# A change to a kernel

A Trainium2 kernel in Tile for eight cores. Each change is traced through the code before it is run; then its result is given, and at the end why.

## The reference

~~~python
import jax, jax.numpy as jnp
from jax import lax
import numpy as np
D_MODEL = 1024
BATCH = 1
SEQ = 1024
DEPTH = 1
CHUNK = 64
N_META = 16
Q_BLOCK = 128
EPS = 1e-6
NEG_INF = -1e30
ROPE_BASE = 10000.0
FOX_HEADS = 8
FOX_HEAD_DIM = D_MODEL // (2 * FOX_HEADS)
FOX_WIDTH = FOX_HEADS * FOX_HEAD_DIM
MLA_HEADS = 8
MLA_NOPE_DIM = 64
MLA_ROPE_DIM = 32
MLA_V_DIM = D_MODEL // (2 * MLA_HEADS)
MLA_Q_RANK = D_MODEL // 4
MLA_KV_RANK = D_MODEL // 8
MLA_QK_DIM = MLA_NOPE_DIM + MLA_ROPE_DIM
MLA_WIDTH = MLA_HEADS * MLA_V_DIM
D_MIX = FOX_WIDTH + MLA_WIDTH
IN_SPLITS = (FOX_WIDTH, FOX_WIDTH, FOX_WIDTH, FOX_HEADS, FOX_WIDTH,
             MLA_Q_RANK, MLA_KV_RANK, MLA_ROPE_DIM, MLA_WIDTH)
D_IN = sum(IN_SPLITS)
kernel_name = "hybrid_fox_mla_parallel_heads"
def _rmsnorm(x, g):
    xf = x.astype(jnp.float32)
    r = lax.rsqrt(jnp.mean(xf * xf, axis=-1, keepdims=True) + EPS)
    return (xf * r * g.astype(jnp.float32)).astype(x.dtype)
def _rope(x, cos, sin):
    half = x.shape[-1] // 2
    x1, x2 = x[..., :half], x[..., half:]
    c, s = cos[None, :, None, :], sin[None, :, None, :]
    return jnp.concatenate([x1 * c - x2 * s, x1 * s + x2 * c], axis=-1)
def _chunk_id(p):
    return jnp.where(p < N_META, 0, 1 + (p - N_META) // CHUNK)
def _chunk_end(p):
    if p < N_META:
        return N_META
    return N_META + ((p - N_META) // CHUNK + 1) * CHUNK
def _block_sweep(q, k, v, scale, key_end, mask_and_bias):
    L = q.shape[1]
    outs = []
    for q0 in range(0, L, Q_BLOCK):
        kend = key_end(q0)
        s = jnp.einsum('bqhd,bkhd->bhqk', q[:, q0:q0 + Q_BLOCK], k[:, :kend]).astype(jnp.float32) * scale
        s = mask_and_bias(s, q0, kend)
        p = jax.nn.softmax(s, axis=-1).astype(v.dtype)
        outs.append(jnp.einsum('bhqk,bkhd->bqhd', p, v[:, :kend]))
    return jnp.concatenate(outs, axis=1)
def _layer(x, norm_pre, norm_post, w_in, b_f, q_norm, w_uq, kv_norm, w_ukv, w_out, cos, sin):
    B, L, _ = x.shape
    h = _rmsnorm(x, norm_pre)
    proj = h @ w_in
    (fq, fk, fv, f_logit, f_gate, c_q, c_kv, k_r, m_gate) = jnp.split(
        proj, np.cumsum(IN_SPLITS)[:-1].tolist(), axis=-1)
    fq = fq.reshape(B, L, FOX_HEADS, FOX_HEAD_DIM)
    fk = fk.reshape(B, L, FOX_HEADS, FOX_HEAD_DIM)
    fv = fv.reshape(B, L, FOX_HEADS, FOX_HEAD_DIM)
    log_f = jax.nn.log_sigmoid((f_logit + b_f).astype(jnp.float32))
    cum = jnp.cumsum(log_f, axis=1).transpose(0, 2, 1)
    def fox_mask_bias(s, q0, kend):
        qpos = q0 + jnp.arange(Q_BLOCK)
        kpos = jnp.arange(kend)
        decay = cum[:, :, q0:q0 + Q_BLOCK, None] - cum[:, :, None, :kend]
        return jnp.where(kpos[None, :] <= qpos[:, None], s + decay, NEG_INF)
    fox = _block_sweep(fq, fk, fv, FOX_HEAD_DIM ** -0.5,
                       lambda q0: q0 + Q_BLOCK, fox_mask_bias)
    fox = fox.reshape(B, L, FOX_WIDTH) * jax.nn.silu(f_gate)
    q = (_rmsnorm(c_q, q_norm) @ w_uq).reshape(B, L, MLA_HEADS, MLA_QK_DIM)
    q = jnp.concatenate([q[..., :MLA_NOPE_DIM], _rope(q[..., MLA_NOPE_DIM:], cos, sin)], axis=-1)
    kv = (_rmsnorm(c_kv, kv_norm) @ w_ukv).reshape(B, L, MLA_HEADS, MLA_NOPE_DIM + MLA_V_DIM)
    k_nope, mv = kv[..., :MLA_NOPE_DIM], kv[..., MLA_NOPE_DIM:]
    k_rope = _rope(k_r[:, :, None, :], cos, sin)
    k = jnp.concatenate([k_nope, jnp.broadcast_to(k_rope, (B, L, MLA_HEADS, MLA_ROPE_DIM))], axis=-1)
    def mla_mask(s, q0, kend):
        cq = _chunk_id(q0 + jnp.arange(Q_BLOCK))
        ck = _chunk_id(jnp.arange(kend))
        return jnp.where(ck[None, :] <= cq[:, None], s, NEG_INF)
    mla = _block_sweep(q, k, mv, MLA_QK_DIM ** -0.5,
                       lambda q0: min(L, _chunk_end(q0 + Q_BLOCK - 1)), mla_mask)
    mla = mla.reshape(B, L, MLA_WIDTH) * jax.nn.silu(m_gate)
    y = jnp.concatenate([fox, mla], axis=-1) @ w_out
    return x + _rmsnorm(y, norm_post)
def setup_float32(seed: int = 0) -> dict:
    key = jax.random.key(0)
    ks = jax.random.split(key, 14)
    n = jax.random.normal
    f32 = jnp.float32
    return {
        "x": n(ks[0], (BATCH, SEQ, D_MODEL), f32),
        "meta": n(ks[1], (N_META, D_MODEL), f32),
        "norm_pre": 1.0 + 0.05 * n(ks[2], (DEPTH, D_MODEL), f32),
        "norm_post": 1.0 + 0.05 * n(ks[3], (DEPTH, D_MODEL), f32),
        "w_in": n(ks[4], (DEPTH, D_MODEL, D_IN), f32) * D_MODEL ** -0.5,
        "b_f": 2.0 + 0.5 * n(ks[5], (DEPTH, FOX_HEADS), f32),
        "q_norm": 1.0 + 0.05 * n(ks[6], (DEPTH, MLA_Q_RANK), f32),
        "w_uq": n(ks[7], (DEPTH, MLA_Q_RANK, MLA_HEADS * MLA_QK_DIM), f32) * MLA_Q_RANK ** -0.5,
        "kv_norm": 1.0 + 0.05 * n(ks[8], (DEPTH, MLA_KV_RANK), f32),
        "w_ukv": n(ks[9], (DEPTH, MLA_KV_RANK, MLA_HEADS * (MLA_NOPE_DIM + MLA_V_DIM)), f32) * MLA_KV_RANK ** -0.5,
        "w_out": n(ks[10], (DEPTH, D_MIX, D_MODEL), f32) * D_MIX ** -0.5,
    }
def reference_float32(x, meta, norm_pre, norm_post, w_in, b_f, q_norm, w_uq, kv_norm, w_ukv, w_out):
    B, S, D = x.shape
    L = S + N_META
    Lp = ((L + Q_BLOCK - 1) // Q_BLOCK) * Q_BLOCK
    h = jnp.concatenate([
        jnp.broadcast_to(meta.astype(x.dtype)[None], (B, N_META, D)),
        x,
        jnp.zeros((B, Lp - L, D), x.dtype)], axis=1)
    pos = jnp.arange(Lp, dtype=jnp.float32)
    inv_freq = ROPE_BASE ** (-jnp.arange(0, MLA_ROPE_DIM, 2, dtype=jnp.float32) / MLA_ROPE_DIM)
    ang = pos[:, None] * inv_freq[None, :]
    cos, sin = jnp.cos(ang).astype(x.dtype), jnp.sin(ang).astype(x.dtype)
    for l in range(DEPTH):
        h = _layer(h, norm_pre[l], norm_post[l], w_in[l], b_f[l], q_norm[l], w_uq[l],
                   kv_norm[l], w_ukv[l], w_out[l], cos, sin)
    return h[:, N_META:N_META + S]
_drawn_inputs = setup_float32
def setup_float32(seed=0):
    import zlib
    import numpy as np
    out = dict(_drawn_inputs(seed))
    spreads = {}
    factors = {'q_norm': 5.054, 'kv_norm': 3.14}
    for name, (base, spread) in spreads.items():
        noise = np.random.default_rng([zlib.crc32(name.encode()), seed]).standard_normal(out[name].shape)
        drawn = base * np.exp(spread * noise) if base else spread * noise
        out[name] = __import__('jax').numpy.asarray(drawn.astype(out[name].dtype))
    for name, factor in factors.items():
        out[name] = (out[name] * factor).astype(out[name].dtype)
    return out
def setup_inputs():
    return {k: jnp.asarray(v).astype(jnp.bfloat16) for k, v in setup_float32(0).items()}
def reference(**inputs):
    out = reference_float32(**{k: v.astype(jnp.float32) for k, v in inputs.items()})
    return jax.tree.map(lambda v: v.astype(jnp.bfloat16), out)
~~~

## The kernel

This version passes the check below. Parts that the changes do not touch are left out, as marked.

~~~python
import numpy as np
import ml_dtypes
from concourse import mybir
import concourse.bass as bass
from concourse.masks import make_identity
BF = mybir.dt.bfloat16
F32 = mybir.dt.float32
A = mybir.AluOpType
AF = mybir.ActivationFunctionType
X = mybir.AxisListType.X
PSUM = bass.MemoryType.PSUM
NEG = -1e30
# ... lines 13 to 15 left out
def _consts():
# ... lines 17 to 25 left out
    cb = np.concatenate([triS, triT, mlaS, mlaT, upper, group, metacol], axis=1).astype(bf)
# ... lines 27 to 29 left out
    rope = np.concatenate([np.cos(ang), np.sin(ang)], axis=1).astype(np.float32)
    return cb, rope
def kernel(tc, ins, outs):
    nc = tc.nc
    cb_np, rope_np = _consts()
    ALL = [list(range(8))]
# ... lines 36 to 38 left out
    with tc.tile_pool(name="sb", bufs=1) as pool, \
            tc.tile_pool(name="rot", bufs=3) as rot, \
            tc.tile_pool(name="pp", bufs=1, space=PSUM) as pp, \
            tc.manual_schedule():
        def bank(tag, bufs, dt=F32, n=512):
            return pp.tile([128, n], dt, name=tag, tag=tag, bufs=bufs)
        def col(ap, n):
            return ap.rearrange("p (k o) -> p k o", o=1).broadcast_to([128, ap.shape[1], n])
        junkw = pool.tile([128, 512], BF, name="junkw")
        nc.vector.memset(junkw[:].bitcast(F32), 0.0)
        xT = pool.tile([128, 8, 1024], BF, name="xT")
# ... lines 50 to 52 left out
        def load_x(t0, t1):
            nc.sync.dma_start_transpose(out=xT[:, :, 128 * t0:128 * t1], in_=x[128 * t0:128 * t1, :])
# ... lines 55 to 59 left out
        dpid = nc.vector.partition_id()
# ... lines 61 to 63 left out
        def load_w(eng, i, dst, off, n=64):
            eng.dma_start(out=dst, in_=w_in[:, :, bass.ds(i * n + off, n)])
# ... lines 66 to 82 left out
        cb = pool.tile([128, 769], BF, name="cb")
        nc.sync.dma_start(out=cb[:], in_=cb_d[:, :])
        triS, triT, mlaS, mlaT = (cb[:, 128 * n:128 * n + 128] for n in range(4))
        bfb = pool.tile([128, 1], BF, name="bfb")
        nc.sync.dma_start(out=bfb[:], in_=ins["b_f"][0:1, bass.ds(pid, 1)].partition_broadcast(128))
        norms = pool.tile([128, 3], BF, name="norms")
        nc.sync.dma_start(out=norms[:, 0:2], in_=ins["q_norm"][0].rearrange("(k p) -> p k", p=128))
        nc.sync.dma_start(out=norms[:, 2:3], in_=ins["kv_norm"][0].rearrange("(k p) -> p k", p=128))
        rope_d = nc.inline_tensor(rope_np)
        rope_own = pool.tile([128, 32], F32, name="rope_own")
        nc.sync.dma_start(out=rope_own[:], in_=rope_d[bass.ds(pid * 128, 128), :])
# ... lines 94 to 100 left out
        nc.sync.dma_start(out=wukv_own[:], in_=ins["w_ukv"][0][:, bass.ds(pid * 128, 128)])
# ... lines 102 to 104 left out
        def late_loads():
# ... lines 106 to 109 left out
            for g in range(4):
                nc.sync.dma_start(out=gpost[32 * g:32 * g + 32, :],
                                  in_=ins["norm_post"][0, 256 * g:256 * g + 256].partition_broadcast(32))
                nc.sync.dma_start(out=xres[32 * g:32 * g + 32, :, :],
                                  in_=xv[bass.ds(pid * 32, 32), :, 256 * g:256 * g + 256])
        eps = pool.tile([128, 1], F32, name="eps")
        nc.vector.memset(eps[:], EPS)
        onec = pool.tile([128, 1], BF, name="onec")
        nc.vector.memset(onec[:], 1.0)
        one32 = pool.tile([128, 1], F32, name="one32")
        nc.vector.memset(one32[:], 1.0)
        ones9 = pool.tile([128, 9], F32, name="ones9")
        nc.vector.memset(ones9[:], 1.0)
        gps0 = pp.tile([128, 8], BF, name="gps0", tag="C", bufs=1)
        nc.tensor.transpose(gps0[:], g8[:], ident_t[0:8, 0:8])
        gpre = pool.tile([128, 8], BF, name="gpre")
        nc.vector.tensor_copy(gpre[:], gps0[:])
        metaG = pool.tile([128, 8, 128], BF, name="metaG")
        pay = pool.tile([128, 8, 322], BF, name="pay")
        qT = pool.tile([128, 1024], BF, name="qT")
        kT = pool.tile([128, 1152], BF, name="kT")
        nc.gpsimd.memset(qT[64:128, :].bitcast(F32), 0.0)
        nc.gpsimd.memset(kT[64:128, :].bitcast(F32), 0.0)
        nc.gpsimd.memset(qT[64:67, :], 1.0)
        nc.gpsimd.memset(kT[96:97, 0:1040], 1.0)
        V = pool.tile([128, 9, 65], BF, name="V")
        nc.gpsimd.memset(V[:, 0:8, 64:65], 1.0)
        ones32 = pool.tile([128, 128], F32, name="ones32")
        nc.gpsimd.memset(ones32[:], 1.0)
        ones32 = ones32[:]
        mcol = {}
        for h in ("fox", "mla"):
            mcol[h] = pool.tile([128, 8, 3], F32, name=f"mcol_{h}")
            nc.gpsimd.memset(mcol[h][:], -3e38)
        kn = pool.tile([128, 8, 97], BF, name="kn")
        nc.gpsimd.memset(kn[:, :, 96:97], 1.0)
        nc.gpsimd.tensor_tensor(metaG[:], xTm[:], col(gpre[:], 128), A.mult)
# ... lines 147 to 164 stand in the diff
        nc.vector.tensor_tensor(wqk[:, :, 64:128], wqk_raw[:, :, 64:128], col(gpre[:], 64), A.mult)
        def fold_wn(c0, c1):
            nc.vector.tensor_tensor(wn[:, :, c0:c1], wn_raw[:, :, c0:c1], col(gpre[:], c1 - c0), A.mult)
        def warm(n, w=512):
            ps = bank("B", 2)
            for _ in range(n):
                nc.tensor.matmul(ps[:, 0:w], lhsT=junkw[:, 0:128], rhs=junkw[:, 0:w], start=True, stop=True)
        r = pool.tile([128, 9], F32, name="r")
# ... lines 173 to 181 stand in the diff
            return xTm[:] if t == 8 else xT[:, :, 128 * t:128 * t + 128]
        def rstd(dst, src, n):
            nc.scalar.activation(dst, src, AF.Ln, bias=eps[:], scale=1.0 / n)
            nc.scalar.activation(dst, dst, AF.Exp, scale=-0.5)
        sqs, qkb, natb = {}, {}, {}
        def square(t):
            sqs[t] = rot.tile([128, 8, 128], BF, name="sq", tag="sq", bufs=5)
            nc.scalar.activation(sqs[t][:], blk(t), AF.Square)
        def qk_mm(t):
            if t % 2 == 0:
                qkb[t] = bank("A", 3)
            ps, src = qkb[t - t % 2], blk(t)
            for k in range(8):
                nc.tensor.matmul(ps[:, 128 * (t % 2):128 * (t % 2) + 128], lhsT=wqk[:, k, :], rhs=src[:, k, :],
                                 start=(k == 0), stop=(k == 7))
        def ss_mm(t):
            for k in range(8):
                nc.tensor.matmul(ssall[:, t:t + 1], lhsT=sqs[t][:, k, :], rhs=onec[:], start=(k == 0), stop=(k == 7))
        def r_of(t0, n):
            rr = r[:, t0:t0 + n]
            rstd(rr, ssall[:, t0:t0 + n], 1024)
            nc.vector.tensor_copy(rh[:, t0:t0 + n], rr)
# ... lines 204 to 210 stand in the diff
                                 start=(k == 0), stop=(k == 7))
        def rb_mm(t0, n):
            rb = bank("C", 1)
            for u in range(n):
                j = t0 + u
                o = rb[:, 128 * u:128 * u + 128]
                nc.tensor.matmul(o, lhsT=rh[:, j:j + 1].to_broadcast([128, 128]), rhs=ident, start=True, stop=False)
                nc.tensor.matmul(o, lhsT=rl[:, j:j + 1].to_broadcast([128, 128]), rhs=ident, start=False, stop=True)
            nc.scalar.copy(rbs[:, 128 * t0:128 * (t0 + n)], rb[:, 0:128 * n])
        def evac(t0, n):
            c0, w, rr = 128 * t0, 128 * n, r[:, t0:t0 + n]
            src = natb[t0][:, 0:193 * n].rearrange("p (b c) -> p b c", b=n)
            zz = z[:, 0:1] if t0 == 8 else z[:, 1 + t0:1 + t0 + n]
# ... lines 224 to 242 stand in the diff
        ncum = pool.tile([128, 9], F32, name="ncum")
        n3 = pool.tile([128, 9, 3], BF, name="n3")
        def logf():
            nc.vector.tensor_scalar(z[:], z[:], bf32[:, 0:1], None, A.add)
            nc.vector.scalar_tensor_tensor(nz[:], z[:], -1.0, z[:], A.mult, A.min)
            nc.scalar.activation(nz[:], nz[:], AF.Exp)
            nc.scalar.activation(nz[:], nz[:], AF.Ln, bias=one32[:])
            nc.vector.scalar_tensor_tensor(lf[:], z[:], 0.0, nz[:], A.min, A.subtract)
            nc.vector.tensor_tensor(lf[:, 0:1], lf[:, 0:1], mcolmask, A.mult)
            nc.vector.memset(pre[:, 0:1], 0.0)
            nc.vector.tensor_tensor_scan(pre[:, 1:9], ones9[:, 0:8], lf[:, 0:8], 0.0, A.mult, A.add)
        def cum_mm():
          cps = bank("C", 1)
          nc.tensor.matmul(cps[:, 0:9], lhsT=upper, rhs=lf[:], start=True, stop=False)
          nc.tensor.matmul(cps[:, 0:9], lhsT=ones32, rhs=pre[:], start=False, stop=True)
          nc.vector.tensor_scalar(ncum[:], cps[:, 0:9], -1.0, None, A.mult)
          nc.vector.tensor_tensor(ncum[:, 0:1], ncum[:, 0:1], mcolmask, A.mult)
          for s in range(3):
              nc.vector.tensor_copy(n3[:, :, s], ncum[:])
              if s < 2:
                  nc.vector.tensor_tensor(ncum[:], ncum[:], n3[:, :, s], A.subtract)
# ... lines 264 to 270 stand in the diff
                nn = 128 * len(tiles)
                if c == 0:
                    nc.scalar.copy(kT[64:67, 512 * c:512 * c + nn], cr[0:3, 0:nn])
                else:
                    nc.vector.tensor_copy(kT[64:67, 512 * c:512 * c + nn], cr[0:3, 0:nn])
        ownG = pool.tile([128, 8, 128], BF, name="ownG")
        rown = pool.tile([128, 1], F32, name="rown")
        qn = pool.tile([128, 8, 96], BF, name="qn")
        rp = pool.tile([128, 8, 64], F32, name="rp")
        e = pool.tile([128, 8, 322], BF, name="e")
        def rope(dst, src, tab, nh, scl, eng=None):
            eng = eng or nc.vector
            c = tab[:, 0:16].rearrange("p (o f) -> p o f", o=1).broadcast_to([128, nh, 16])
            s = tab[:, 16:32].rearrange("p (o f) -> p o f", o=1).broadcast_to([128, nh, 16])
            tmp = rot.tile([128, nh, 64], F32, name="rp", tag=f"rp{nh}", bufs=2)
            for o, (xs, t) in enumerate((((0, 16), c), ((16, 32), s), ((0, 16), s), ((16, 32), c))):
                if scl is None:
                    eng.tensor_tensor(tmp[:, :, 16 * o:16 * o + 16], src[:, :, xs[0]:xs[1]], t, A.mult)
                else:
                    eng.scalar_tensor_tensor(tmp[:, :, 16 * o:16 * o + 16], src[:, :, xs[0]:xs[1]], scl, t, A.mult, A.mult)
            eng.tensor_tensor(dst[:, :, 0:16], tmp[:, :, 0:16], tmp[:, :, 16:32], A.subtract)
            eng.tensor_tensor(dst[:, :, 16:32], tmp[:, :, 32:48], tmp[:, :, 48:64], A.add)
        latb = {}
        ro, rm = rown[:], r[:, 8:9]
        cl = pool.tile([128, 416], BF, name="cl")
        clm = pool.tile([128, 160], BF, name="clm")
        junk = pool.tile([128, 256], F32, name="junk")
        s2 = pool.tile([128, 3], F32, name="s2")
# ... lines 299 to 317 stand in the diff
            tp = bank("B", 2, BF, 1024)
# ... lines 319 to 327 stand in the diff
                 rope_meta[:], 1, None, nc.gpsimd)
        def mla_q(n):
            qp = bank("A", 3)
            for k in range(2):
# ... lines 332 to 345 stand in the diff
            nc.scalar.activation(knm[:, 0:64], kvm[:, 0:64], AF.Copy, scale=rs2[:, 2:3])
            nc.scalar.activation(Vm[:, 0:64], kvm[:, 64:128], AF.Copy, scale=rs2[:, 2:3])
        def mla_tk():
            tk = bank("B", 2, BF, 1024)
            for hh in range(8):
                nc.tensor.transpose(tk[0:97, 128 * hh:128 * hh + 128], kn[:, hh, :], ident)
            nc.scalar.copy(pay[0:97, :, 128:256], tk[0:97, :].rearrange("p (h c) -> p h c", h=8))
        def mla_tm():
            tm = bank("C", 1, BF, 1024)
            nc.tensor.transpose(tm[0:97, 0:128], knm[:], ident)
            nc.scalar.copy(kTm[0:97, :], tm[0:97, 0:128])
        def mla_tq():
            tq = bank("B", 2, BF, 1024)
            for hh in range(8):
                nc.tensor.transpose(tq[0:96, 128 * hh:128 * hh + 128], qn[:, hh, :], ident)
            nc.vector.tensor_copy(pay[0:96, :, 0:128], tq[0:96, :].rearrange("p (h c) -> p h c", h=8))
        def mla_send():
            with tc.collective(replica_groups=ALL, shared_outs=[e[:]], sems=1) as cc:
                (s0,) = cc.sems
                inc = cc.remote_dma_broadcast_einops(e[:], pay[:], remote_sem=s0, rearrange="R P S F -> S P R F")
                cc.wait_inc(s0, inc, acquire=[e[:]])
        def q_of(h, i, rows):
            return qT[0:rows, 128 * i:128 * i + 128] if h == "fox" else e[0:rows, i, 0:128]
        def k_of(h, j, rows):
            if h == "fox":
                return kT[0:rows, 128 * j:128 * j + 128]
            return kTm[0:rows, :] if j == 8 else e[0:rows, j, 128:256]
        def v_of(h, j):
            if h == "fox":
                return V[:, j, :]
            return Vm[:] if j == 8 else e[:, j, 256:321]
        def kspan(h, j0, j1, rows):
            if h == "fox":
                return kT[0:rows, 128 * j0:128 * j1].rearrange("p (j c) -> p j c", c=128)
            return e[0:rows, j0:j1, 128:256]
        def max_meta(h):
            ps = bank("B", 2)
            for i in range(8):
                nc.tensor.matmul(ps[:, 16 * i:16 * i + 16], lhsT=q_of(h, i, 128), rhs=k_of(h, 8, 128)[:, 0:16],
                                 start=True, stop=True)
            nc.vector.tensor_reduce(mcol[h][:, :, 2], ps[:, 0:128].rearrange("p (i c) -> p i c", i=8), axis=X, op=A.max)
        def max_block(h, i):
            for c in range(i // 4 + 1):
                j0, j1 = 4 * c, min(i + 1, 4 * c + 4)
                n = 128 * (j1 - j0)
                ps = bank("B", 2)
                last = j1 == i + 1
                nc.tensor.matmul(ps[:, 0:n], lhsT=q_of(h, i, 128), rhs=kspan(h, j0, j1, 128), start=True, stop=not last)
# ... lines 394 to 426 stand in the diff
                if j == 8:
                    Obank[h, i] = bank("O", 2)[:, 0:65]
                nc.tensor.matmul(Obank[h, i], lhsT=P[:, 128 * u:128 * u + 128], rhs=v_of(h, j),
                                 start=(j == 8), stop=(j == i))
                if j == i:
                    finish_block(h, i)
        def soft_group(grp):
            ps = bank("A", 3)
            for u, (h, i, j) in enumerate(grp):
                o = ps[:, 128 * u:128 * u + 128]
                diag = j == i
                nc.tensor.matmul(o, lhsT=k_of(h, j, 128), rhs=q_of(h, i, 128), start=True, stop=not diag)
                if diag:
                    nc.tensor.matmul(o, lhsT=ident, rhs=triT if h == "fox" else mlaT, start=False, stop=True)
            P = rot.tile([128, 512], BF, name="P", tag="P", bufs=4)
            n = 128 * len(grp)
            nc.scalar.activation(P[:, 0:n], ps[:, 0:n], AF.Exp, scale=1.0 if grp[0][0] == "fox" else 96.0 ** -0.5)
            pend.append((P, grp))
            if len(pend) > 2:
                flush()
        def groups(h, i0, i1):
            tiles = [(h, i, j) for i in range(i0, i1) for j in [8] + list(range(i + 1))]
            return [tiles[n:n + 4] for n in range(0, len(tiles), 4)]
        yw = outs[0][0]
        def piece(p):
            tp2 = bank("B", 2, BF, 1024)
            for u in range(2):
                nc.tensor.transpose(tp2[:, 128 * u:128 * u + 128], mix[:, 2 * p + u, :], ident)
            mt = rot.tile([128, 8, 32], BF, name="mt", tag="mt", bufs=2)
            nc.vector.tensor_copy(mt[:].rearrange("p s f -> p (s f)"), tp2[:, 0:256])
            em = rot.tile([128, 8, 32], BF, name="em", tag="em", bufs=2)
            with tc.collective(replica_groups=ALL, shared_outs=[em[:]], sems=1) as cc:
                (s0,) = cc.sems
                inc = cc.remote_dma_broadcast_einops(em[:], mt[:], remote_sem=s0, rearrange="R P S F -> S P R F")
                cc.wait_inc(s0, inc, acquire=[em[:]])
            return em
        def outproj(p, em):
            yp = bank("A", 3)
            for rr_ in range(8):
                for g in range(4):
                    nc.tensor.matmul(yp[32 * g:32 * g + 32, 0:256], lhsT=em[:, rr_, :], rhs=wout[:, rr_, 256 * g:256 * g + 256],
                                     start=(rr_ == 0), stop=(rr_ == 7), tile_position=(0, 32 * g))
            js = rot.tile([128, 256], F32, name="js", tag="js", bufs=2)
            s1 = rot.tile([128, 1], F32, name="s1", tag="s1", bufs=2)
            nc.scalar.activation(js[:], yp[:, 0:256], AF.Square, accum_out=s1[:])
            gps = bank("C", 1)
            nc.tensor.matmul(gps[:, 0:1], lhsT=group, rhs=s1[:], start=True, stop=True)
            r1 = rot.tile([128, 1], F32, name="r1", tag="r1", bufs=2)
            rstd(r1[:], gps[:, 0:1], 1024)
            t1 = rot.tile([128, 256], F32, name="t1", tag="t1", bufs=2)
            nc.vector.scalar_tensor_tensor(t1[:], yp[:, 0:256], r1[:, 0:1], gpost[:], A.mult, A.mult)
            yo = rot.tile([128, 256], BF, name="yo", tag="yo", bufs=2)
            nc.vector.tensor_tensor(yo[:], t1[:], xres[:, p, :], A.add)
            yg = rot.tile([128, 8, 256], BF, name="yg", tag="yg", bufs=2)
            with tc.collective(replica_groups=ALL, shared_outs=[yg[:]], sems=1) as cc:
                (s0,) = cc.sems
                inc = cc.remote_dma_broadcast_einops(yg[:], yo[:], remote_sem=s0, repeat="R p f -> S p R f")
                cc.wait_inc(s0, inc, acquire=[yg[:]])
            for g in range(4):
                dst = yw[256 * p:256 * p + 256, 256 * g:256 * g + 256].rearrange("(r t) f -> t r f", r=8)
                nc.sync.dma_start(out=dst, in_=yg[32 * g:32 * g + 32, :, :])
        warm(8)
        square(0)
        qk_mm(0)
        warm(2)
        square(1)
        qk_mm(1)
        ss_mm(0)
# ... lines 495 to 617 stand in the diff
~~~

## The check

Each version is built for the chip and then run in the instruction-level simulator with its race detector on. The run must end, and the outputs must be finite and agree with the reference within bounds. A version can fail by a data race, a semaphore race, a deadlock, NaN or inf, wrong values, a read of memory that it has not written, or a refusal by the build. The simulator fills memory that was never written with NaN and refuses most reads of bytes that still belong to an earlier tile. Tile gives a tile its slot at its first write; tiles of one tag take their slots in the order in which the code first writes them, while other ready work may be reordered; a deadlock over slots is found when the kernel is built.

## Change 1, to the kernel above

~~~diff
--- before.py
+++ after.py
@@ -147,18 +147,19 @@
         nc.gpsimd.memset(pay[:].bitcast(F32), 0.0)
         nc.gpsimd.memset(pay[:, :, 320:321], 1.0)
         upper_t = pool.tile([128, 257], F32, name="upper_t")
-        nc.gpsimd.tensor_copy(upper_t[:], cb[:, 512:769])
         upper, group, mcolmask = upper_t[:, 0:128], upper_t[:, 128:256], upper_t[:, 256:257]
         knm = pool.tile([128, 97], BF, name="knm")
         Vm = pool.tile([128, 65], BF, name="Vm")
         kTm = pool.tile([128, 128], BF, name="kTm")
         nc.gpsimd.memset(kTm[:].bitcast(F32), 0.0)
-        for dst in (V[:, 8, 64:65], knm[:, 96:97], Vm[:, 64:65]):
-            nc.gpsimd.tensor_copy(dst, mcolmask)
         norm32 = pool.tile([128, 3], F32, name="norm32")
-        nc.gpsimd.tensor_copy(norm32[:], norms[:])
         bf32 = pool.tile([128, 1], F32, name="bf32")
-        nc.gpsimd.tensor_copy(bf32[:], bfb[:])
+        def late_setup():
+            nc.gpsimd.tensor_copy(upper_t[:], cb[:, 512:769])
+            for dst in (V[:, 8, 64:65], knm[:, 96:97], Vm[:, 64:65]):
+                nc.gpsimd.tensor_copy(dst, mcolmask)
+            nc.gpsimd.tensor_copy(norm32[:], norms[:])
+            nc.gpsimd.tensor_copy(bf32[:], bfb[:])
         wn = pool.tile([128, 8, 193], BF, name="wn")
         wqk = pool.tile([128, 8, 128], BF, name="wqk")
         nc.vector.scalar_tensor_tensor(wqk[:, :, 0:64], wqk_raw[:, :, 0:64], 0.125, col(gpre[:], 64), A.mult, A.mult)
@@ -173,9 +174,6 @@
         rh = pool.tile([128, 9], BF, name="rh")
         rl = pool.tile([128, 9], BF, name="rl")
         z = pool.tile([128, 9], F32, name="z")
-        gates = pool.tile([128, 8, 128], F32, name="gates")
-        gE = pool.tile([128, 8, 128], F32, name="gE")
-        gs = pool.tile([128, 8, 128], BF, name="gs")
         rbs = pool.tile([128, 1152], F32, name="rbs")
         ssall = bank("O", 2)
         def blk(t):
@@ -204,7 +202,7 @@
             nc.vector.tensor_tensor(rl[:, t0:t0 + n], rr, rh[:, t0:t0 + n], A.subtract)
         def nat_mm(t):
             if t % 2 == 0:
-                natb[t] = bank("B", 2)
+                natb[t] = bank("O", 2) if t == 8 else bank("B", 2)
             ps, src = natb[t - t % 2], blk(t)
             for k in range(8):
                 nc.tensor.matmul(ps[:, 193 * (t % 2):193 * (t % 2) + 193], lhsT=src[:, k, :], rhs=wn[:, k, :],
@@ -224,19 +222,22 @@
             nc.vector.tensor_tensor(zz, src[:, :, 192], rr, A.mult)
             nc.vector.tensor_tensor(V[:, t0:t0 + n, 0:64], src[:, :, 0:64], col(rr, 64), A.mult)
             if t0 < 8:
-                nc.vector.tensor_tensor(gates[:, t0:t0 + n, :], src[:, :, 64:192], col(rr, 128), A.mult)
+                nc.vector.tensor_tensor(gates[t0 // 4][:, t0 % 4:t0 % 4 + n, :], src[:, :, 64:192], col(rr, 128), A.mult)
         def evac_qk(t0, n):
             c0, w = 128 * t0, 128 * n
             if t0 < 8:
                 nc.vector.tensor_tensor(qT[0:64, c0:c0 + w], qkb[t0][0:64, 0:w], rbs[0:64, c0:c0 + w], A.mult)
             nc.vector.tensor_tensor(kT[0:64, c0:c0 + w], qkb[t0][64:128, 0:w], rbs[64:128, c0:c0 + w], A.mult)
-        def silu(t0, n):
-            gh = gE[:, t0:t0 + n, :]
-            nc.gpsimd.tensor_scalar(gh, gates[:, t0:t0 + n, :], -1.0, 80.0, A.mult, A.min)
-            nc.scalar.activation(gh, gh, AF.Exp)
-            nc.scalar.activation(gh, gh, AF.Ln, bias=one32[:])
-            nc.scalar.activation(gh, gh, AF.Exp, scale=-1.0)
-            nc.gpsimd.tensor_tensor(gs[:, t0:t0 + n, :], gates[:, t0:t0 + n, :], gh, A.mult)
+        gates = [pool.tile([128, 4, 128], F32, name=f"gates{h}") for h in range(2)]
+        gE = [pool.tile([128, 4, 128], F32, name=f"gE{h}") for h in range(2)]
+        gs = [pool.tile([128, 4, 128], BF, name=f"gs{h}") for h in range(2)]
+        def silu_a(h):
+            nc.gpsimd.tensor_scalar(gE[h][:], gates[h][:], -1.0, 80.0, A.mult, A.min)
+        def silu_b(h):
+            nc.scalar.activation(gE[h][:], gE[h][:], AF.Exp)
+            nc.scalar.activation(gE[h][:], gE[h][:], AF.Ln, bias=one32[:])
+            nc.scalar.activation(gE[h][:], gE[h][:], AF.Exp, scale=-1.0)
+            nc.gpsimd.tensor_tensor(gs[h][:], gates[h][:], gE[h][:], A.mult)
         nz = pool.tile([128, 9], F32, name="nz")
         lf = pool.tile([128, 9], F32, name="lf")
         pre = pool.tile([128, 9], F32, name="pre")
@@ -264,7 +265,7 @@
         def cum_rows():
             for c in range(3):
                 tiles = range(4 * c, min(9, 4 * c + 4))
-                cr = bank("C", 1)
+                cr = bank("B", 2) if c < 2 else bank("C", 1)
                 for u, j in enumerate(tiles):
                     src = 0 if j == 8 else j + 1
                     nc.tensor.matmul(cr[0:3, 128 * u:128 * u + 128], lhsT=n3[:, src, :], rhs=ident, start=True, stop=True)
@@ -299,19 +300,20 @@
         rs2 = pool.tile([128, 3], F32, name="rs2")
         cT = pool.tile([128, 512], BF, name="cT")
         kr1 = pool.tile([128, 1, 32], BF, name="kr1")
+        qr = pool.tile([128, 8, 32], F32, name="qr")
         def mla_lat():
             nc.vector.tensor_copy(rown[:], r[:, bass.ds(dpid, 1)])
             lat = bank("A", 3)
             for k in range(8):
                 nc.tensor.matmul(lat[:, 0:416], lhsT=ownG[:, k, :], rhs=wlat[:, k, :], start=(k == 0), stop=(k == 7))
-            latm = bank("A", 3)
+            latm = bank("O", 2)
             for k in range(8):
                 nc.tensor.matmul(latm[:, 0:160], lhsT=metaG[:, k, :], rhs=wlat[:, k, 256:416], start=(k == 0), stop=(k == 7))
             nc.vector.tensor_scalar(cl[:], lat[:, 0:416], ro, None, A.mult)
             nc.vector.tensor_scalar(clm[:], latm[:, 0:160], rm, None, A.mult)
-            nc.scalar.activation(junk[:], lat[:, 0:256], AF.Square, scale=ro, accum_out=s2[:, 0:1])
-            nc.scalar.activation(junk[:, 0:128], lat[:, 256:384], AF.Square, scale=ro, accum_out=s2[:, 1:2])
-            nc.scalar.activation(junk[:, 0:128], latm[:, 0:128], AF.Square, scale=rm, accum_out=s2[:, 2:3])
+            nc.scalar.activation(junk[:], cl[:, 0:256], AF.Square, accum_out=s2[:, 0:1])
+            nc.scalar.activation(junk[:, 0:128], cl[:, 256:384], AF.Square, accum_out=s2[:, 1:2])
+            nc.scalar.activation(junk[:, 0:128], clm[:, 0:128], AF.Square, accum_out=s2[:, 2:3])
             rstd(rs2[:, 0:1], s2[:, 0:1], 256)
             rstd(rs2[:, 1:3], s2[:, 1:3], 128)
         def mla_tp():
@@ -319,9 +321,9 @@
             for n in range(3):
                 nc.tensor.transpose(tp[:, 128 * n:128 * n + 128], cl[:, 128 * n:128 * n + 128], ident)
             nc.tensor.transpose(tp[:, 384:512], clm[:, 0:128], ident)
-            nc.scalar.activation(cT[:, 0:128], tp[:, 0:128], AF.Copy, scale=norm32[:, 0:1])
+            nc.vector.tensor_scalar(cT[:, 0:128], tp[:, 0:128], norm32[:, 0:1], None, A.mult)
             nc.vector.tensor_scalar(cT[:, 128:256], tp[:, 128:256], norm32[:, 1:2], None, A.mult)
-            nc.scalar.activation(cT[:, 256:512], tp[:, 256:512], AF.Copy, scale=norm32[:, 2:3])
+            nc.vector.tensor_scalar(cT[:, 256:512], tp[:, 256:512], norm32[:, 2:3], None, A.mult)
             rope(kr1[:], cl[:, 384:416].rearrange("p (o f) -> p o f", o=1), rope_own[:], 1, None, nc.gpsimd)
             nc.gpsimd.tensor_copy(kn[:, :, 64:96], kr1[:].broadcast_to([128, 8, 32]))
             rope(knm[:, 64:96].rearrange("p (o f) -> p o f", o=1), clm[:, 128:160].rearrange("p (o f) -> p o f", o=1),
@@ -332,14 +334,20 @@
                 nc.tensor.matmul(qp[:, 0:384], lhsT=cT[:, 128 * k:128 * k + 128], rhs=wuq[:, k, 384 * n:384 * n + 384],
                                  start=(k == 0), stop=(k == 1))
             v = qp[:, 0:384].rearrange("p (h c) -> p h c", h=4)
+            nc.scalar.activation(qr[:, 4 * n:4 * n + 4, :], v[:, :, 64:96], AF.Copy, scale=rs2[:, 0:1])
             nc.scalar.activation(qn[:, 4 * n:4 * n + 4, 0:64], v[:, :, 0:64], AF.Copy, scale=rs2[:, 0:1])
-            rope(qn[:, 4 * n:4 * n + 4, 64:96], v[:, :, 64:96], rope_own[:], 4, rs2[:, 0:1])
+            if n == 1:
+                rope(qn[:, :, 64:96], qr[:], rope_own[:], 8, None)
         def mla_kv(n):
             kvp = bank("A", 3)
             nc.tensor.matmul(kvp[:], lhsT=cT[:, 256:384], rhs=wukv[:, 512 * n:512 * n + 512], start=True, stop=True)
             v = kvp[:].rearrange("p (h c) -> p h c", h=4)
-            nc.vector.tensor_scalar(kn[:, 4 * n:4 * n + 4, 0:64], v[:, :, 0:64], rs2[:, 1:2], None, A.mult)
-            nc.scalar.activation(pay[:, 4 * n:4 * n + 4, 256:320], v[:, :, 64:128], AF.Copy, scale=rs2[:, 1:2])
+            if n == 0:
+                nc.scalar.activation(kn[:, 0:4, 0:64], v[:, :, 0:64], AF.Copy, scale=rs2[:, 1:2])
+                nc.scalar.activation(pay[:, 0:4, 256:320], v[:, :, 64:128], AF.Copy, scale=rs2[:, 1:2])
+            else:
+                nc.vector.tensor_scalar(kn[:, 4:8, 0:64], v[:, :, 0:64], rs2[:, 1:2], None, A.mult)
+                nc.vector.tensor_scalar(pay[:, 4:8, 256:320], v[:, :, 64:128], rs2[:, 1:2], None, A.mult)
         def mla_kvm():
             kvm = bank("C", 1)
             nc.tensor.matmul(kvm[:, 0:128], lhsT=cT[:, 384:512], rhs=wukv_own[:], start=True, stop=True)
@@ -394,33 +402,34 @@
                 if last:
                     nc.tensor.matmul(ps[:, n - 128:n], lhsT=ident, rhs=triS if h == "fox" else mlaS, start=False, stop=True)
                 nc.vector.tensor_reduce(mcol[h][:, i, c:c + 1], ps[:, 0:n], axis=X, op=A.max)
-            if i % 4 == 3:
-                half = i // 4
-                m1 = rot.tile([128, 4], F32, name="m1", tag="m1")
-                nc.vector.tensor_reduce(m1[:], mcol[h][:, 4 * half:4 * half + 4, :], axis=X, op=A.max)
-                mb = rot.tile([128, 4], BF, name="mb", tag="mb")
+            if i % 2:
+                m1 = rot.tile([128, 2], F32, name="m1", tag="m1")
+                nc.vector.tensor_reduce(m1[:], mcol[h][:, i - 1:i + 1, :], axis=X, op=A.max)
+                mb = rot.tile([128, 2], BF, name="mb", tag="mb")
                 nc.vector.tensor_scalar(mb[:], m1[:], -1.0, None, A.mult)
-                mbs[h, half] = mb
+                mbs[h, i // 2] = mb
         mbs = {}
-        def max_rows(h, half):
-            mb = mbs[h, half]
+        def max_rows(h, p):
+            mb = mbs[h, p]
             ps = bank("C", 1)
-            for u in range(4):
+            for u in range(2):
                 nc.tensor.matmul(ps[:, 128 * u:128 * u + 128], lhsT=mb[:, u:u + 1].to_broadcast([128, 128]), rhs=ident,
                                  start=True, stop=True)
             if h == "fox":
-                nc.scalar.copy(qT[96:97, 512 * half:512 * half + 512], ps[96:97, :])
+                nc.scalar.copy(qT[96:97, 256 * p:256 * p + 256], ps[96:97, 0:256])
             else:
-                nc.scalar.copy(e[96:97, 4 * half:4 * half + 4, 0:128], ps[96:97, :].rearrange("p (j c) -> p j c", c=128))
+                nc.scalar.copy(e[96:97, 2 * p:2 * p + 2, 0:128], ps[96:97, 0:256].rearrange("p (j c) -> p j c", c=128))
         mix = pool.tile([128, 8, 128], BF, name="mix")
         Obank = {}
+        finished = set()
         pend = []
         def finish_block(h, i):
             O = Obank.pop((h, i))
+            finished.add((h, i))
             rc = rot.tile([128, 1], F32, name="rc", tag="rc")
             nc.vector.reciprocal(rc[:], O[:, 64:65])
             o0 = 0 if h == "fox" else 64
-            nc.vector.scalar_tensor_tensor(mix[:, i, o0:o0 + 64], O[:, 0:64], rc[:, 0:1], gs[:, i, o0:o0 + 64], A.mult, A.mult)
+            nc.vector.scalar_tensor_tensor(mix[:, i, o0:o0 + 64], O[:, 0:64], rc[:, 0:1], gs[i // 4][:, i % 4, o0:o0 + 64], A.mult, A.mult)
         def flush():
             P, grp = pend.pop(0)
             for u, (h, i, j) in enumerate(grp):
@@ -495,123 +504,122 @@
         ss_mm(1)
         fold_wn(0, 64)
         fold_wn(64, 128)
+        warm(2)
+        square(2)
         r_of(0, 2)
-        warm(3)
-        square(2)
         qk_mm(2)
         fold_wn(128, 193)
         nat_mm(0)
         nat_mm(1)
         rb_mm(0, 2)
         square(3)
-        square(8)
         qk_mm(3)
         ss_mm(2)
+        square(8)
         evac(0, 2)
         evac_qk(0, 2)
         ss_mm(3)
-        ss_mm(8)
         r_of(2, 2)
-        nc.vector.tensor_tensor(ownG[:], xT[:, :, bass.ds(dpid * 128, 128)], col(gpre[:], 128), A.mult)
         square(4)
-        square(5)
         nat_mm(2)
         nat_mm(3)
+        ss_mm(8)
         rb_mm(2, 2)
+        square(5)
+        r_of(8, 1)
+        evac(2, 2)
+        evac_qk(2, 2)
+        silu_a(0)
+        square(6)
+        nc.vector.tensor_tensor(ownG[:], xT[:, :, bass.ds(dpid * 128, 128)], col(gpre[:], 128), A.mult)
+        square(7)
+        nat_mm(8)
+        qk_mm(8)
         qk_mm(4)
         qk_mm(5)
         ss_mm(4)
         ss_mm(5)
-        square(6)
-        square(7)
-        r_of(8, 1)
-        evac(2, 2)
-        evac_qk(2, 2)
-        r_of(4, 2)
+        rb_mm(8, 1)
+        evac(8, 1)
+        evac_qk(8, 1)
+        ss_mm(6)
+        ss_mm(7)
+        r_of(4, 4)
+        mla_lat()
         nat_mm(4)
         nat_mm(5)
-        rb_mm(4, 2)
-        ss_mm(6)
-        ss_mm(7)
-        r_of(6, 2)
+        rb_mm(4, 4)
+        late_setup()
+        mla_tp()
+        silu_b(0)
         evac(4, 2)
         evac_qk(4, 2)
-        mla_lat()
         nat_mm(6)
         nat_mm(7)
-        mla_tp()
-        nat_mm(8)
         evac(6, 2)
-        evac(8, 1)
         logf()
-        rb_mm(6, 2)
-        rb_mm(8, 1)
+        silu_a(1)
         qk_mm(6)
+        mla_q(0)
+        mla_q(1)
         qk_mm(7)
         evac_qk(6, 2)
-        mla_q(0)
-        mla_q(1)
         cum_mm()
-        qk_mm(8)
-        evac_qk(8, 1)
         mla_kv(0)
         mla_kv(1)
+        mla_kvm()
         cum_rows()
-        mla_kvm()
         mla_tk()
         mla_tm()
         max_meta("fox")
+        max_block("fox", 0)
+        max_block("fox", 1)
         mla_tq()
         mla_send()
         late_loads()
-        for i in range(4):
-            max_block("fox", i)
-        silu(0, 4)
-        max_block("fox", 4)
+        max_block("fox", 2)
+        max_block("fox", 3)
         max_rows("fox", 0)
-        max_block("fox", 5)
-        fg = groups("fox", 0, 4)
-        soft_group(fg[0])
-        max_block("fox", 6)
-        soft_group(fg[1])
-        max_block("fox", 7)
-        soft_group(fg[2])
-        silu(4, 4)
-        soft_group(fg[3])
-        max_rows("fox", 1)
-        fg = groups("fox", 4, 8)
-        for n, g in enumerate(fg):
-            soft_group(g)
-            if n == 1:
+        silu_b(1)
+        ems = {}
+        outd = []
+        clock = [0]
+        when = {}
+        def advance():
+            clock[0] += 1
+            q = len(ems)
+            if q < 4 and ("mla", 2 * q + 1) in finished:
+                ems[q] = piece(q)
+                when[q] = clock[0]
+            q = len(outd)
+            if q in ems and clock[0] - when[q] >= 4:
+                outproj(q, ems[q])
+                outd.append(0)
+        todo = []
+        for step in range(8):
+            h, p = ("fox", "mla")[step // 4], step % 4
+            todo += [(h, i, j) for i in (2 * p, 2 * p + 1) for j in [8] + list(range(i + 1))]
+            grps = []
+            while len(todo) >= 4:
+                grps.append(todo[:4])
+                todo = todo[4:]
+            blocks = []
+            if step + 2 < 8:
+                h2, p2 = ("fox", "mla")[(step + 2) // 4], (step + 2) % 4
+                blocks = [(h2, 2 * p2), (h2, 2 * p2 + 1)]
+            if step == 2:
                 max_meta("mla")
-            if 1 < n < 6:
-                max_block("mla", n - 2)
-        max_block("mla", 4)
-        max_rows("mla", 0)
-        max_block("mla", 5)
-        mg = groups("mla", 0, 4)
-        soft_group(mg[0])
-        max_block("mla", 6)
-        soft_group(mg[1])
-        max_block("mla", 7)
-        soft_group(mg[2])
-        soft_group(mg[3])
-        max_rows("mla", 1)
-        ems = {}
-        mg = groups("mla", 4, 8)
-        for n, g in enumerate(mg):
-            soft_group(g)
-            if n == 1:
-                ems[0] = piece(0)
-            if n == 2:
-                ems[1] = piece(1)
-            if n == 3:
-                outproj(0, ems[0])
-            if n == 5:
-                ems[2] = piece(2)
-                outproj(1, ems[1])
+            for n in range(max(len(grps), len(blocks) + 1)):
+                if n < len(grps):
+                    soft_group(grps[n])
+                if n == 0 and step + 1 < 8:
+                    max_rows(("fox", "mla")[(step + 1) // 4], (step + 1) % 4)
+                if n > 0 and n - 1 < len(blocks):
+                    max_block(*blocks[n - 1])
+                advance()
         while pend:
             flush()
-        ems[3] = piece(3)
-        outproj(2, ems[2])
-        outproj(3, ems[3])
+        advance()
+        while len(outd) < 4:
+            outproj(len(outd), ems[len(outd)])
+            outd.append(0)
~~~

### Trace

1. The diff, in order.
 - Setup hunk: the GpSimd copies filling `upper_t`, the three ones-columns, `norm32` and `bf32` move into `late_setup()`.
 - Tiles hunk: `gates`, `gE`, `gs` become lists of two `[128, 4, 128]` tiles; `silu` splits into `silu_a` and `silu_b`.
 - `nat_mm`: tile 8 takes tag O instead of B.
 - `cum_rows`: c = 0, 1 take tag B; c = 2 keeps C.
 - `mla_lat`: `latm` on tag O; squares read `cl`/`clm` in SBUF. New tile `qr`.
 - `mla_tp`, `mla_q`, `mla_kv`: engine swaps; one rope over 8 heads through tag `rp8`.
 - `max_block`/`max_rows`: pairs of query blocks instead of fours.
 - `finish_block`: a `finished` set and the split `gs`.
 - Main sequence: reordered, with a step loop and `advance()`.

2. `late_setup`: does any read precede it? It is called after `rb_mm(4, 4)`, before `mla_tp()`.
 - `norm32` is first read in `mla_tp`. `bf32` and `mcolmask` are first read in `logf`, and `upper` in `cum_mm`; all come later.
 - `knm[:, 96:97]` is read in `mla_tm`, `Vm`/`V` columns 64 in the softmax products, `group` in `outproj`. All are later.
 - `evac(8, 1)` runs earlier but in `V` writes only `V[:, 8, 0:64]`.
 The sources `cb`, `norms`, `bfb` are loaded at the top. Every consumer follows its writer.

3. Split gates. `evac` closes over `gates`, defined below it but before the first call. `evac(0,2)` fills `gates[0][:, 0:2]` and `evac(2,2)` fills `[2:4]`; then `silu_a(0)`. `evac(4,2)` and `evac(6,2)` fill `gates[1]` before `silu_a(1)`. `silu_b(0)` and `silu_b(1)` both precede the first `soft_group`, so `gs[i // 4]` is written before any `finish_block`. For i = 7 the index is `gs[1][:, 3, ...]`, in range. The four distinct names per list keep the tiles apart in a pool of `bufs=1`, as `mcol_{h}` does.

4. PSUM count: A 3, B 2, C 1, O 2 is 8 banks, which the Trainium skill gives as the whole of PSUM. Could tag O lock up?
 - First writes in order: `ssall` (at `ss_mm(0)`), `natb[8]`, `latm`, then the `Obank` tiles.
 - `natb[8]` takes the second slot while `ssall` lives; both fit.
 - `latm` needs one of them released. `ssall` is last read by `r_of(4, 4)`, `natb[8]` by `evac(8, 1)`; both come before `mla_lat()`.
 - `latm` is last read by the `clm` write, long before `Obank`. Each `Obank` is finished before the next one starts.
 No cycle on O.

5. Tag A order: qkb0, qkb2, qkb8, qkb4, lat, qkb6, qp0, qp1, kvp0, kvp1, then soft groups and `yp`.
 - qkb4 needs qkb0: `evac_qk(0, 2)` is earlier. lat needs qkb2: `evac_qk(2, 2)` is earlier.
 - qkb6 needs qkb8: `evac_qk(8, 1)` is earlier. qp0 needs lat: read out in `mla_lat`. qp1 needs qkb4: `evac_qk(4, 2)` is earlier.
 - kvp0 needs qp0, read out in `mla_q(0)`; `evac_qk(6, 2)` precedes `mla_kv(0)` too. `qk_mm(7)` runs after the two `mla_q`, but writes qkb6, still held.
 Later A tiles are consumed where they are made.

6. Tag B order: three warm tiles, nat0, nat2, nat4, tp, nat6, cr0, cr1, tk, and so on. nat4 needs nat0 (`evac(0, 2)` done); tp needs nat2 (`evac(2, 2)` done); nat6 needs tp, read out in `mla_tp`; cr0 and cr1 need nat4 and nat6, with `evac(4, 2)` and `evac(6, 2)` earlier. Tag C holds one tile at a time, each drained in its own function. Closed.

7. Tag `sq` has 5 slots; the squares go 0, 1, 2, 3, 8, 4, 5, 6, 7. The sixth, tile 4, needs square 0's slot: `ss_mm(0)` is earlier. Tiles 5, 6, 7 need 1, 2, 3, whose `ss_mm` are also earlier.

8. Accumulation in `ssall`: the Trainium skill's PSUM page says the first matmul of a group clears the written-bits of its whole bank on the 32-partition quadrants it writes, not its data. Each `ss_mm(t)` closes its eight matmuls before another group starts there, so a finished column keeps its sum. The same holds for `qk_mm(6)` finished before `qk_mm(7)` in one bank, and for each `rb_mm(4, 4)` column block, which closes its two matmuls before the next (4 × 128 = 512 columns, exactly one bank).

9. Statistics order. `r_of(0,2)` follows `ss_mm(1)`; `r_of(2,2)` follows `ss_mm(3)`; `r_of(8,1)` follows `ss_mm(8)`; `r_of(4,4)` follows `ss_mm(7)`. `mla_lat` reads `r[:, bass.ds(dpid, 1)]` and all of r is written by then. `rb_mm(8,1)` fills `rbs[:, 1024:1152]` right before `evac_qk(8,1)`. `logf` reads all nine columns of z, after evac 0, 2, 8, 4, 6.

10. MLA arithmetic. `cl` is `lat * ro` rounded to bfloat16, so squaring it without scale gives the same sum within rounding. `tp` reads from PSUM by VectorE are legal in bfloat16, with one PSUM input and an SBUF output. `qr[:, 4n:4n+4, :]` is filled for n = 0 and 1 before the rope at n == 1; its inputs are SBUF float32 starting at partition 0. The swapped `kn` and `pay` writes cover heads 0:4 and 4:8. Space grows by 1 KiB for `qr` and about 2 KiB for `rp8` over `rp4`, which is small; the total cannot be formed because loads are left out.

11. Row 96 of q must stay zero until that block's maximum is taken. Is it? `max_rows(h, p)` writes only blocks 2p and 2p+1.
 - Before the loop: blocks fox 0 to 3, then `max_rows("fox", 0)`.
 - Step 0: rows fox 1, then blocks 4, 5. Step 1: rows fox 2, blocks 6, 7.
 - Step 2: `max_meta("mla")`, rows fox 3, blocks mla 0, 1. Step 3: rows mla 0, blocks mla 2, 3. Step 6: rows mla 3, no blocks.
 Each block precedes its rows, each row write precedes its softmax step, and `max_meta("mla")` precedes any write to row 96 of `e`. `mb` has three slots, with at most two alive.

12. Groups. Tile counts per fox step are 5, 9, 13, 17. Carries are 1, 2, 3, 0; groups are 1, 2, 3, 5, total 11. So no group mixes fox and mla, and the one Exp scale per group is right. `pend` reaches 3 against four `P` slots.

13. `advance()` over mla groups g1 to g11 (1, 2, 3, 5 per step). `soft_group(gk)` flushes g(k-2). Block 1 ends in g2, so `piece(0)` comes at g4; block 3 ends in g4, `piece(1)` at g6; block 5 ends in g7, `piece(2)` at g9. The clock gap of 4 gives `outproj(0)` at g8 and `outproj(1)` at g10. After draining, `advance()` finds ("mla", 7) and issues `piece(3)`; the gap for `outproj(2)` is 3, so the last loop issues 2 and 3. Does `em`, with two slots, hold? `piece(2)` follows `outproj(0)` and `piece(3)` follows `outproj(1)`. The collectives appear in one fixed order on all cores, the same order as before the change.

14. Weighing: no fault survived. The riskiest new access is `latm` on tag O beside the long-lived `ssall`; it is closed by `r_of(4, 4)` and `evac(8, 1)` standing before `mla_lat()`. The residual risk is in the unseen space total. The forecast is that it passes.

Verdict before the run: it passes the check (chance of passing: 88 in 100).

### Result

The version passed the check.

## Why change 1 passed

A near version produced NaN or inf:

~~~text
concourse.bass_interp.WorkerFailure: Worker process crashed during simulation: 1 (exit code 1), 2 (exit code 1), 3 (exit code 1), 4 (exit code 1), 5 (exit code 1), 6 (exit code 1), 7 (exit code 1), 8 (exit code 1)
Worker 1 raised bass_rust.NonfiniteError: B_1097 has 8192 nan elements, 25%
(The other workers' errors are in this exception's `raised`, and on stderr.)
~~~

From that version to this one:

~~~diff
--- before.py
+++ after.py
@@ -422,7 +422,9 @@
         mix = pool.tile([128, 8, 128], BF, name="mix")
         Obank = {}
+        finished = set()
         pend = []
         def finish_block(h, i):
             O = Obank.pop((h, i))
+            finished.add((h, i))
             rc = rot.tile([128, 1], F32, name="rc", tag="rc")
             nc.vector.reciprocal(rc[:], O[:, 64:65])
@@ -581,4 +583,17 @@
         silu_b(1)
         ems = {}
+        outd = []
+        clock = [0]
+        when = {}
+        def advance():
+            clock[0] += 1
+            q = len(ems)
+            if q < 4 and ("mla", 2 * q + 1) in finished:
+                ems[q] = piece(q)
+                when[q] = clock[0]
+            q = len(outd)
+            if q in ems and clock[0] - when[q] >= 4:
+                outproj(q, ems[q])
+                outd.append(0)
         todo = []
         for step in range(8):
@@ -602,15 +617,9 @@
                 if n > 0 and n - 1 < len(blocks):
                     max_block(*blocks[n - 1])
-                if step == 5 and n == 2:
-                    ems[0] = piece(0)
-                if step == 6 and n == 2:
-                    ems[1] = piece(1)
-                    outproj(0, ems[0])
-                if step == 7 and n == 2:
-                    ems[2] = piece(2)
-                    outproj(1, ems[1])
+                advance()
         while pend:
             flush()
-        ems[3] = piece(3)
-        outproj(2, ems[2])
-        outproj(3, ems[3])
+        advance()
+        while len(outd) < 4:
+            outproj(len(outd), ems[len(outd)])
+            outd.append(0)
~~~

The version that passed calls `piece(p)` only once the MLA blocks that it reads from `mix` are finished in program order; the near version called it at fixed loop positions. Tile orders a read only after writes traced before it, so `finish_block` must be written first. `soft_group` holds two groups in `pend`, so issuing group k flushes group k-2. MLA block 1 has its last tile in the second MLA group, and that group is flushed only when the fourth is issued. `("mla", 2 * q + 1) in finished` holds `piece(0)` until then. Blocks finish in order, and the fox halves finish earlier.

The near version called `piece(0)` at `step == 5 and n == 2`. By then three MLA groups were issued and only the first flushed. Block 0 was finished, but `mix[:, 1, 64:128]` had never been written, and the simulator fills such memory with NaN. After the transpose that is 64 partitions by 128 columns, 8192 elements, out of 128 × 256 = 32768 in `tp2[:, 0:256]`: the message's 8192 and 25%. `bank` names each tile by its tag and `tp2` has tag B, which agrees with the name `B_1097`. By the same count `piece(1)` and `piece(2)` were in time there: blocks 3 and 5 end in the fourth and seventh groups, flushed at the sixth and ninth.

The deciding rule comes from the code order together with the check's fill of unwritten memory.

On a chip. No chip run of this version is shown, and a pass in the simulator leaves that open.

The trace in hindsight. The forecast was right. Step 13 decided it: it derived from the two-group lag that "`piece(0)` comes at g4", one group later than the near version's call. It did not single out the `finished` test as the guard, and step 14 named `latm` as the riskiest access instead; that slot order also holds, since `r_of(4, 4)` and `evac(8, 1)` precede `mla_lat()`. The recount of groups (1, 2, 3, 5), clock gaps (4, 4, 3), tag orders and `rp8` bytes agrees. Two details of the trace are wrong without touching the forecast. Step 3 speaks of four distinct names per list, but `range(2)` gives two per list, six in all. Step 2 has `mcolmask` first read in `logf`, but `late_setup` itself reads it first, right after its copy into `upper_t`. The pass settles the SBUF total, which step 10 left open because loads are left out.

To carry over. When a software-pipelined loop is regrouped, count how many groups the pending queue still holds at each consumer's call, and confirm that the last producer block has been flushed in program order before the consumer is written.
